# A change to a kernel

A Trainium2 kernel in raw Bass. Each change is traced through the code before it is run; then its result is given, and at the end why.

## The inputs

From the reference program:

~~~python
D_MODEL = 1024
BATCH = 1
SEQ = 1024
DEPTH = 1
DEC_BATCH = 8
DEC_SEQ = 4
PAST_LEN = 512
PAGE_SIZE = 128
N_BRANCH = 4
BRANCH_W = D_MODEL // 4
H_A = 4
HD_A = BRANCH_W // H_A
Q_BLOCK = 128
SB_BIAS_INIT = -8.0
H_B = 4
DK_B = BRANCH_W // H_B
DV_B = BRANCH_W // H_B
CHUNK_B = 64
W_C = BRANCH_W
H_C = 4
CONV_C = 4
RG_C = 8.0
W_D = BRANCH_W
POOL_WINDOWS = (2, 4, 8, 16)
POOL_G = len(POOL_WINDOWS)
POOL_HIST = max(POOL_WINDOWS) - 1
D_FF = 2816
CONV_F = 3
D_PLE = 256
EPS = 1e-6
IN_SIZES = (BRANCH_W,) * 10 + (N_BRANCH * D_MODEL,)
F32 = jnp.float32
kernel_name = 'hybrid_sb_hgrn2_rglru_pool_decoder_step'
~~~

The reference program's inputs, by name, type and shape:

~~~text
x_prompt: float32 [1, 1024, 1024]
x_sample: float32 [8, 4, 1024]
cache_k: float32 [1, 40, 128, 4, 64]
cache_v: float32 [1, 40, 128, 4, 64]
state_hgrn: float32 [1, 8, 4, 64, 64]
state_rglru_h: float32 [1, 8, 256]
state_rglru_conv: float32 [1, 8, 3, 256]
state_pool: float32 [1, 8, 15, 256]
state_ffn_conv: float32 [1, 8, 2, 5632]
page_table: int32 [8, 4]
p_prompt: float32 [1, 1, 1024, 256]
p_sample: float32 [1, 8, 4, 256]
norm_mix: float32 [1, 1024]
w_in: float32 [1, 1024, 6656]
q_norm: float32 [1, 64]
k_norm: float32 [1, 64]
sb_bias: float32 [1, 4]
lb_logits: float32 [1, 256]
hgrn_norm: float32 [1, 64]
conv_c_w: float32 [1, 4, 256]
conv_c_b: float32 [1, 256]
w_rg_a: float32 [1, 4, 64, 64]
b_rg_a: float32 [1, 256]
w_rg_x: float32 [1, 4, 64, 64]
b_rg_x: float32 [1, 256]
lam: float32 [1, 256]
w_pool: float32 [1, 4, 64, 64]
pool_scale: float32 [1, 256]
w_branch: float32 [1, 4, 256, 1024]
w_out: float32 [1, 1024, 1024]
norm_ffn: float32 [1, 1024]
w_up: float32 [1, 1024, 5632]
conv_f_w: float32 [1, 3, 5632]
conv_f_b: float32 [1, 5632]
w_down: float32 [1, 2816, 1024]
norm_ple: float32 [1, 1024]
w_ple_gate: float32 [1, 1024, 1024]
w_ple: float32 [1, 256, 1024]
~~~

## The kernel

This version passes the check below. Parts that the changes do not touch are left out, as marked.

~~~python
from contextlib import ExitStack
import numpy as np
import concourse.bass as bass
from concourse import mybir
F32 = mybir.dt.float32
F32R = mybir.dt.float32r
I32 = mybir.dt.int32
ALU = mybir.AluOpType
ACT = mybir.ActivationFunctionType
ds = bass.ds
P = 128
D = 1024
SEQ = 1024
DB, DL = 8, 4
NS = DB * DL
T = SEQ + NS
KD = D // P
# ... lines 18 to 22 left out
FF = 2816
NF = FF // P
DPLE = 256
KP = DPLE // P
# ... lines 27 to 29 left out
SPAN = T // 3
SPANS = tuple((g * SPAN, SPAN) for g in range(3))
HIST = 15
EXT = HIST + SEQ + DB * (HIST + DL)
XD, GC, GB, QA = range(8, 16, 2)
# ... lines 35 to 42 left out
def table(*entries):
    at, n = {}, 0
    for name, width in entries:
        at[name] = n
# ... lines 47 to 55 left out
LATE = 8 - EARLY
UP = KD // 2
PLE = UP + NF
DOWN_BANKS = (0, 1, 2, 6, 7, 3, 4, 5)
PIECES = 3 * KD
# ... lines 61 to 66 left out
SPLITS = ZB + FILLS
MLO, ULO = SPLITS, SPLITS + 4 * LATE
# ... lines 69 to 72 left out
ITEMS = 4 * NCH + 1
# ... lines 74 to 83 left out
def parts(place):
    first = 0
# ... lines 86 to 90 left out
assert sum(n for _, n in PLACES) == 3 * FILLS
# ... lines 92 to 98 left out
class Link:
    def __init__(self, eng, sem):
        self.eng, self.sem, self.base, self.n = eng, sem, 0, 0
    def __call__(self, *inss):
        for ins in inss:
# ... lines 104 to 106 left out
    def rounds(self, times, body):
        first = self.n
        body(0)
        per = self.n - first
        with self.eng.Fori(1, times) as i:
            self.base, self.n = i * per, first
            body(i)
            assert self.n == first + per
        self.base, self.n = 0, first + times * per
def rounds(eng, times, body):
    body(0)
    with eng.Fori(1, times) as i:
        body(i)
def wait_prior(eng, sem, value):
    if not isinstance(value, int) or value > 0:
        eng.wait_ge(sem, value)
def program(nc, a, o):
    with ExitStack() as ctx:
        def sb(name, shape, dt=F32):
            return ctx.enter_context(nc.sbuf_tensor(name, shape, dt))
        sems = {}
        def S(name):
            if name not in sems:
                sems[name] = ctx.enter_context(nc.semaphore(name))
            return sems[name]
# ... lines 132 to 135 left out
        fpar = sb("fpar", [P, NF, 8])
        small = sb("small", [P, 96])
        pt = sb("pt", [1, DB * PAGES], I32)
        arena_at = -(-nc.sbuf_base // 32) * 32
        H = sb("H", [P, KD, T])
        BIG = sb("BIG", [P, 16 * T + NR])
        assert nc.sbuf_base == arena_at + 4 * (24 * T + NR)
        FH = sb("FH", [P, NF, 2, DB, 2])
        FO = sb("FO", [P, NF, 2, 18])
        Z = BIG[:, 0:16 * T].rearrange("p (c t) -> p c t", c=16)
        R0 = 16 * T
        ps = [ctx.enter_context(nc.psum_tensor(f"ps{s}", [P, 1536], F32)) for s in range(2)]
        pst = [ctx.enter_context(nc.psum_tensor(f"pst{s}", [P, 512], F32)) for s in range(2)]
        gates = nc.dram_tensor("gates", (FILLS, P, T), F32, kind="Internal").ap()
        spill = nc.dram_tensor("spill", (2, P, 2, T), F32, kind="Internal").ap()
        def rounded(name, word, *shape):
            at = arena_at + 4 * (8 * T + word)
            return nc.alloc_sbuf_tensor_at(name, [P, *shape], F32R, offset=at, align_bytes=32)[:]
        def pc(name, j=0, n=1):
            return par[:, PAR[name] + j:PAR[name] + j + n]
        def cc(name, n=P, j=0, p=P):
            return con[0:p, CON[name] + j:CON[name] + j + n]
        class Region:
            def __init__(self, at=0):
                self.at = R0 + at
            def take(self, *shape):
                n = 1
                for s in shape:
                    n *= s
                v = BIG[:, self.at:self.at + n]
                self.at += n
                assert self.at <= R0 + NR, self.at - R0
                names = "abcd"[:len(shape)]
                if len(shape) > 1:
                    v = v.rearrange(f"p ({' '.join(names)}) -> p {' '.join(names)}",
                                    **{x: s for x, s in zip(names, shape)})
                return v
        RING_AT = 16096
        GST_AT = RING_AT + 6 * KD * P
        Hu = Z[:, 0:KD, :]
        xs = Region().take(KD, T)
# ... lines 177 to 193 left out
        FB = r.take(2, T)
        QB = r.take(2, T)
# ... lines 196 to 223 left out
        wTs, wTn = FOf[:, 0:PAST], FOf[0:NS, PAST:PAST + P]
# ... lines 225 to 229 left out
        r = Region()
        MIX = r.take(KD, T)
        at = RING_AT - 5 * T - 2 * KD * P
        assert at >= KD * T
        r = Region(at)
        early = r.take(EARLY, T)
        SIG = r.take(2, T)
        mwb = r.take(2, 4, 2, P)
        assert r.at == R0 + RING_AT
        uraw = r.take(2, KD, P)
        Uh = rounded("Uh", r.at, 2, KD, P)
# ... lines 241 to 259 stand in the diff
            return ps[s].rearrange("p (g t) -> p g t", g=3)[:, :, 0:SPAN]
        def spans(x):
            return (x.rearrange("p o (g t) -> p (o g) t", g=3) if len(x.shape) == 3 else
                    x.rearrange("p (g t) -> p g t", g=3))
        def m_slot(u):
            return u % 2 if u < EARLY else 1
        block = ctx.enter_context(nc.Block())
        @block.sync
        def _(sp):
            sp.dma_start(zw[:, 0], a["wz"][0]).then_inc(S("zk_in0"), 16)
            sp.dma_start(par[:], a["par"]).then_inc(S("params_in"), 16)
            for k in range(KD):
                sp.dma_start(xs[:, k, :], a["x"][k]).then_inc(S(f"x_in{X_SEMS[k]}"), 16)
                if k == KD - 3:
                    sp.dma_start(con[:], a["con"]).then_inc(S(f"x_in{X_SEMS[-1]}"), 16)
# ... lines 275 to 283 left out
            sp.dma_start(fpar[:], a["fpar"]).then_inc(S("tables_in"), 16)
            sp.dma_start(FH[:], a["fhist"]).then_inc(S("tables_in"), 16)
# ... lines 286 to 296 left out
            def z_wait(user):
                sp.wait_ge(S(f"z_free{USERS.index(user) % 2}"), USERS.index(user) // 2 + 1)
# ... lines 299 to 415 left out
            with sp.Fori(1, 4) as i:
                tiles(i, lambda half: outer("wo", i, half))
                for q in range(2):
                    sp.wait_ge(S(f"x_in{q}"), i * 16 + 16)
                    sp.dma_start(X[:, ds(i * 2 + q, 1), :], a["x"][ds(i * 2 + q, 1)].rearrange("o p t -> p o t"))\
                        .then_inc(S(f"x_in{q}"), 16)
            up_weights(0)
            up_weights(1)
            sp.wait_ge(S("n2_h"), 8)
            sp.dma_start(draw, a["wd"][0]).then_inc(S("d_in"), 16)
            with sp.Fori(1, 11) as i:
                up_weights(i * 2)
                sp.wait_ge(S("d_lo"), i)
                sp.dma_start(draw, a["wd"][ds(i, 1)].rearrange("o p k d m -> (o p) k d m")).then_inc(S("d_in"), 16)
# ... lines 430 to 433 left out
            sp.wait_ge(S("d_lo"), NF // 2)
            sp.dma_start(draw, a["wpl"]).then_inc(S("d_in"), 16)
            sp.wait_ge(S("g_ready"), NF)
            sp.dma_start(V, a["pe"]).then_inc(S("pe_in"), 16)
            sp.wait_ge(S("d_added"), 11 * PIECES)
# ... lines 439 to 445 left out
        def _(pe):
            def dense(out, w, rhs, kk, first=True, last=True):
                ins = None
                for k in range(kk):
                    for g, (t0, n) in enumerate(SPANS):
                        ins = nc.tensor.matmul(psb(3 * out + g), w[:, k], rhs[:, k, t0:t0 + n],
                                               start=first and k == 0, stop=last and k == kk - 1)
                return ins
            def whole(out, w, rhs, first=True, last=True):
                for g, (t0, n) in enumerate(SPANS):
                    ins = nc.tensor.matmul(psb(3 * out + g), w, rhs[:, t0:t0 + n], start=first, stop=last)
                return ins
            def fill(p, halves=(0, 1)):
                u, part = divmod(p, 3)
                if 0 in halves:
                    if part == 0:
                        pe.wait_ge(S("w_lo"), ZB + u + 1)
                    if fill_before(p):
                        pe.wait_ge(S("gate_out"), fill_before(p))
                for k in range(4 * halves[0], 4 * halves[-1] + 4):
                    for w, x in ((Uh, Hh), (Uh, Hl), (Ul, Hh)):
                        ins = nc.tensor.matmul(psb(fill_bank(p)), w[:, u % 2, k], x[:, k, part * PART:part * PART + PART],
# ... lines 468 to 482 stand in the diff
                    pe.wait_ge(S("n1_ss"), 8)
                    for g, (t0, n) in enumerate(SPANS):
                        if g == 2:
                            pe.wait_ge(S("n1_ln"), 1)
                        nc.tensor.matmul(pst[g % 2][:, 0:n], cc("mean"), SS[:, t0:t0 + n], start=True, stop=True)\
                            .then_inc(S("norm_sum"), 1)
# ... lines 489 to 493 left out
                    if s or k == KD - 1:
                        ins.then_inc(S("zc_done"), 1)
            def slot_of(user):
                n = USERS.index(user)
                pe.wait_ge(S(f"z_free{n % 2}"), n // 2)
                return n % 2
# ... lines 500 to 506 stand in the diff
                whole(slot_of(user), w, x).then_inc(S("cd_done"), 1)
            def turned_v(n, x):
                for g in range(3):
                    m = 3 * n + g
                    if m >= 2:
                        pe.wait_ge(S("vt_free"), m - 1)
                    for c in range(4 * g, min(4 * g + 4, NCH + 1)):
                        w = P if c < NCH else NS
                        ins = nc.tensor.transpose(pst[m % 2][0:w, (c % 4) * P:(c % 4) * P + P], x[:, c * P:c * P + w],
                                                  cc("ident"))
                    ins.then_inc(S("vt_done"), 1)
            for k in range(KD):
                pe.wait_ge(S("h_lo"), k + 1)
                for s in range(2):
                    if k == 0:
                        slot_of(("XD0", "XD1")[s])
                        pe.wait_ge(S("w_lo"), s + 1)
# ... lines 524 to 719 left out
            for s in range(ITEMS + 2):
# ... lines 721 to 732 left out
                ahead = head_of(s + 2) if s + 2 < ITEMS else None
# ... lines 734 to 747 left out
            pe.sem_inc(S("as_pv"), 1)
            pe.wait_ge(S("as_out"), 3)
            for e in range(2):
                for i in range(2):
                    ins = nc.tensor.transpose(pst[0][:, (2 * e + i) * P:(2 * e + i) * P + P],
                                              osb[:, e * HW + i * P:e * HW + i * P + P], cc("ident"))
            ins.then_inc(S("as_pv"), 1)
            pe.wait_ge(S("a_over"), 2)
            def m_round(i):
                for u in range(8):
# ... lines 758 to 760 left out
                    if u == 4:
                        pe.wait_ge(S("mb_in"), i * 16 + 16)
                    if u >= EARLY:
                        v = u - EARLY
                        pe.wait_ge(S("w_lo"), i * LATE + (MLO + v + 1))
                        if v == 0:
# ... lines 767 to 773 stand in the diff
                        wait_prior(pe, S("m_pfree"), i * 8 + (u - 1))
                    if u >= EARLY or u == 1:
                        wait_prior(pe, S("m_pfree"), i * 8 + (u if u > 1 else 0))
                    if isinstance(i, int) and u == 2:
                        pe.wait_ge(S("c_rows"), 32)
                    if isinstance(i, int) and u == 3:
                        pe.wait_ge(S("d_rows"), 32)
                    dense(m_slot(u), mwb[:, q, n], Z[:, BRANCH_AT[n]:BRANCH_AT[n] + 2, :], 2)\
# ... lines 782 to 803 stand in the diff
                    elif n == 0:
# ... lines 805 to 858 stand in the diff
            link = Link(act, S("act_chain"))
            def rstd(src, dst):
                link(nc.scalar.activation(spans(dst), src, ACT.Ln, bias=epsc))
                return nc.scalar.activation(dst, dst, ACT.Exp, scale=-0.5)
            epsc = small[:, 90:91]
            act.wait_ge(S("lam_steps"), 1)
            for k in range(KD):
                act.wait_ge(S(f"x_in{X_SEMS[k]}"), X_COUNTS[k])
                if k >= 2:
                    act.wait_ge(S("n1_ss"), k - 1)
                nc.scalar.activation(SQ[:, k % 2], xs[:, k, :], ACT.Square).then_inc(S("n1_sq"), 1)
            act.preload_act_table_set("natural_log_exp_and_others")
            for g, (t0, n) in enumerate(SPANS):
                act.wait_ge(S("norm_sum"), g + 1)
                nc.scalar.activation(RS[:, t0:t0 + n], pst[g % 2][:, 0:n], ACT.Ln, bias=epsc).then_inc(S("n1_ln"), 1)
            act.wait_ge(S("n1_ln"), 3)
            nc.scalar.activation(RS, RS, ACT.Exp, scale=-0.5).then_inc(S("norm_rs"), 1)
            act.wait_ge(S("lam_steps"), 2)
            nc.scalar.activation(small[:, 4:6], small[:, 2:4], ACT.Exp, scale=-1.0).then_inc(S("c_exp"), 1)
            for k in range(KD):
                if k == 2:
                    for i in range(2):
                        act.wait_ge(S("zc_done"), KD + i)
                        nc.scalar.activation(spans(XC[:, i]), slab(i), ACT.Copy).then_inc(S(f"z_free{i}"), 1)
                act.wait_ge(S("h_n"), k + 1)
                nc.scalar.activation(Hh[:, k], xs[:, k, :], ACT.Copy).then_inc(S("h_hi"), 1)
            def z_out(user, dst):
                act.wait_ge(S("z_done"), RING.index(user) + 1)
                nc.scalar.activation(spans(dst), slab(USERS.index(user) % 2), ACT.Copy)\
                    .then_inc(S(f"z_free{USERS.index(user) % 2}"), 1)
            def z_wait(user):
                act.wait_ge(S(f"z_free{USERS.index(user) % 2}"), USERS.index(user) // 2 + 1)
            def rates(i):
                if i:
                    act.wait_ge(S("c_scanned"), i)
                for g, (dst, bias) in enumerate(((cR, "b_rg_a"), (cI, "b_rg_x"))):
                    act.wait_ge(S("cd_done"), (1, 5)[i] + g)
                    nc.scalar.activation(spans(dst), slab(g), ACT.Sigmoid, bias=pc(bias, i)).then_inc(S(f"z_free{g}"), 1)
                for g in range(2):
                    z_wait(f"C{i}{g}")
            def decay(i):
                link(nc.scalar.activation(cA, cR, ACT.Exp, scale=small[:, 20 + i:21 + i]))
                nc.scalar.activation(cB, cA, ACT.Square).then_inc(S("c_a"), 1)
                nc.scalar.activation(cR, cR, ACT.Tanh, scale=small[:, 22 + i:23 + i]).then_inc(S("c_a"), 1)
# ... lines 903 to 908 left out
            def turned_v(n):
                for g in range(3):
                    m = 3 * n + g
                    act.wait_ge(S("vt_done"), m + 1)
                    j, t0, nt, w = (n + 2) % 4, 4 * g, (4, 4, 1)[g], (P, P, NS)[g]
# ... lines 914 to 1057 left out
            def turned(s):
                n = head_of(s)
                for g in range(TURNS[s], TURNS[s + 1]):
# ... lines 1061 to 1069 left out
                    nc.scalar.activation(dst, src, ACT.Copy).then_inc(S("a_tfree"), 1)
            for s in range(ITEMS + 3):
# ... lines 1072 to 1075 left out
                if s == SAMPLE_AT + DB + 3:
                    act.wait_ge(S("as_sc"), 1)
                    nc.scalar.activation(sc[:, 0:PAST], ps[0][:, 512:512 + PAST], ACT.Copy).then_inc(S("as_out"), 1)
# ... lines 1079 to 1083 left out
            nc.scalar.activation(osb, ps[0][:, 0:512], ACT.Copy).then_inc(S("as_out"), 1)
            def late_high(i, v):
                act.wait_ge(S(f"uw_in{v % 2}"), i * (16 * LATES[v % 2]) + 16 * (v // 2 + 2))
                nc.scalar.activation(Uh[:, v % 2], uraw[:, v % 2], ACT.Copy).then_inc(S("late_hi"), 1)
            def m_round(i, last=False):
                for u in range(8):
                    if u < EARLY:
                        act.wait_ge(S(f"early_in{min(u, 1)}"), i * 16 + 16)
                    else:
                        act.wait_ge(S("m_gate"), i * LATE + (u - EARLY + 1))
# ... lines 1094 to 1099 left out
                if not last:
# ... lines 1101 to 1106 left out
            rounds(act, 3, m_round)
            m_round(3, True)
            def tile_high(r, half):
                act.wait_ge(S(f"uw_in{half}"), r * 16 + 16 * (4 * LATES[half] + 2))
                nc.scalar.activation(Uh[:, half], uraw[:, half], ACT.Copy).then_inc(S("late_hi"), 1)
            tile_high(0, 0)
            for k in range(KD):
                if k == 2:
# ... lines 1115 to 1136 stand in the diff
                    c = i * 2 + q
# ... lines 1138 to 1158 stand in the diff
                        if q == 1 and half == 0:
# ... lines 1160 to 1168 stand in the diff
            act.preload_act_table_set("natural_log_exp_and_others")
            for q in range(2):
# ... lines 1171 to 1178 stand in the diff
            for q in range(2):
# ... lines 1180 to 1199 stand in the diff
            rounds(act, 3, p_round)
            p_round(3, True)
        @block.vector
        def _(dve):
            v = nc.vector
            link = Link(dve, S("dve_chain"))
            v.memset(small[:, 90:91], EPS).then_inc(S("lam_steps"), 1)
            dve.wait_ge(S("params_in"), 16)
            for k in range(KD):
                dve.wait_ge(S(f"x_in{X_SEMS[k]}"), X_COUNTS[k])
                v.tensor_scalar(Hu[:, k, :], xs[:, k, :], pc("norm_mix", k), None, ALU.mult).then_inc(S("n1_x"), 1)
# ... lines 1211 to 1213 left out
                else:
                    dve.wait_ge(S("n1_ss"), k)
                    v.tensor_tensor(SS, SS, SQ[:, k % 2], ALU.add).then_inc(S("n1_ss"), 1)
# ... lines 1217 to 1219 left out
            dve.wait_ge(S("norm_rs"), 1)
            dve.wait_ge(S("n1_x"), KD)
            def h_norm(k):
                v.tensor_tensor(xs[:, k, :], Hu[:, k, :], RS, ALU.mult).then_inc(S("h_n"), 1)
            def h_low(k):
                dve.wait_ge(S("h_hi"), k + 1)
                dve.wait_ge(S("zc_done"), k + 1 if k < KD - 1 else KD + 1)
                v.tensor_tensor(Hl[:, k], xs[:, k, :], Hh[:, k].bitcast(F32), ALU.subtract).then_inc(S("h_lo"), 1)
# ... lines 1228 to 1251 left out
            for i in range(2):
# ... lines 1253 to 1257 left out
                ys = y[:, SEQ:T].rearrange("p (b t) -> p b t", b=DB)
# ... lines 1259 to 1316 left out
            for i in range(2):
                kk, qq, gg = FB[:, i], QB[:, i], Z[:, GB + i, :]
# ... lines 1319 to 1422 left out
            rs = nrs
# ... lines 1424 to 1476 left out
            dve.sem_inc(S("a_over"), 2)
            def mixed_low(k):
                dve.wait_ge(S("mix_hi"), k + 1)
                v.tensor_tensor(Ml[:, k], MIX[:, k], Hh[:, k].bitcast(F32), ALU.subtract).then_inc(S("mix_lo"), 1)
            def m_round(i, last=False):
                for q in range(2):
                    for n in range(4):
# ... lines 1484 to 1493 left out
                        if n == 0:
                            dve.sem_inc(S("m_added"), 1)
                        elif n < 3:
                            v.tensor_tensor(ACC, ACC, sig, ALU.add).then_inc(S("m_added"), 1)
                            dve.wait_ge(S("m_added"), i * 8 + (u + 1))
                        else:
                            c = i * 2 + q
                            dst = MIX[:, c:c + 1, :] if isinstance(i, int) else MIX[:, ds(c, 1), :]
                            v.tensor_tensor(dst, ACC.rearrange("p (o t) -> p o t", o=1),
                                            sig.rearrange("p (o t) -> p o t", o=1), ALU.add)\
                                .then_inc(S("m_added"), 1)
                            dve.wait_ge(S("m_added"), i * 8 + (u + 1))
                            dve.sem_inc(S("mix_ready"), 1)
            rounds(dve, 3, m_round)
# ... lines 1508 to 1541 stand in the diff
            dve.wait_ge(S("tables_in"), 64)
            def u_round(i):
                for q in range(2):
# ... lines 1545 to 1597 stand in the diff
                    wait_prior(dve, S(f"y_out{q}"), i * 16)
                    x = X[:, c:c + 1, :] if isinstance(i, int) else X[:, ds(c, 1), :]
                    v.tensor_tensor(yout[:, q:q + 1, :], x, sigp[:, q:q + 1, :], ALU.add).then_inc(S("y_ready"), 1)
            rounds(dve, 4, p_round)
        @block.gpsimd
        def _(pool):
            def split(r_):
# ... lines 1605 to 1614 left out
                nc.gpsimd.tensor_copy(Uh[:, s_], uraw[:, s_]).then_inc(S("w_hi"), 1)
                pool.wait_ge(S("w_hi"), r_ + 1)
                nc.gpsimd.tensor_tensor(Ul[:, s_], uraw[:, s_], Uh[:, s_].bitcast(F32), ALU.subtract)\
                    .then_inc(S("w_lo"), 1)
                if r_ + 2 < ZB + FILLS:
                    pool.wait_ge(S("w_lo"), r_ + 1)
# ... lines 1621 to 1624 left out
            def late_low(n, v):
                pool.wait_ge(S("late_hi"), n)
                nc.gpsimd.tensor_tensor(Ul[:, v % 2], uraw[:, v % 2], Uh[:, v % 2].bitcast(F32), ALU.subtract)\
                    .then_inc(S("w_lo"), 1)
# ... lines 1629 to 1632 left out
            def tile_low(r, half):
                pool.wait_ge(S("late_hi"), r * 2 + (4 * LATE + half + 1))
                nc.gpsimd.tensor_tensor(Ul[:, half], uraw[:, half], Uh[:, half].bitcast(F32), ALU.subtract)\
                    .then_inc(S("w_lo"), 1)
# ... lines 1637 to 1660 left out
                    nc.gpsimd.tensor_tensor(Gl, V, Gh.bitcast(F32), ALU.subtract).then_inc(S("g_ready"), 1)
# ... lines 1662 to 1705 left out
def kernel(**inputs):
# ... lines 1707 to 1740 left out
    fpar = np.concatenate([cw, x["conv_f_b"][0].reshape(1, 2, NF, P)], 0).transpose(3, 2, 1, 0).reshape(P, NF, 8)
    fhist = x["state_ffn_conv"][0].reshape(DB, 2, 2, NF, P).transpose(4, 3, 2, 0, 1)
# ... lines 1743 to 1767 left out
    ins = {k[3:]: nc.dram_tensor(k, v.shape, mybir.dt.from_np(v.dtype), kind="ExternalInput").ap()
           for k, v in arrays.items()}
# ... lines 1770 to 1777 left out
    fo = g["ffn_out"].transpose(3, 2, 1, 0).reshape(18, 2 * FF)
# ... lines 1779 to 1791 left out
~~~

## The check

Each version is built for the chip and then run in the instruction-level simulator with its race detector on. The run must end, and the outputs must be finite and agree with the reference within bounds. A version can fail by a data race, a semaphore race, a deadlock, NaN or inf, wrong values, a read of memory that it has not written, or a refusal by the build. The simulator fills memory that was never written with NaN and refuses most reads of bytes that still belong to an earlier tile.

## Change 1, to the kernel above

~~~diff
--- before.py
+++ after.py
@@ -241,19 +241,35 @@
         Ul = rounded("Ul", r.at + 2 * KD * P, 2, KD, P)
         ACC = Region(r.at - R0 + 4 * KD * P).take(T)
         Hh, Hl = rounded("Hh", -8 * T, KD, T), rounded("Hl", 0, KD, T)
-        X = Z[:, 0:KD, :]
-        r = Region(at)
-        r.take(2, KD, P)
-        nSQ, nSS, nRS, ntmp = r.take(T), r.take(T), r.take(T), r.take(2, T)
+        X, raw = Z[:, 0:KD, :], Z[:, KD:2 * KD, :]
         Ml = rounded("Ml", R0, KD, T)
         Fl = rounded("Fl", 8 * T, KD, T)
+        Nh = rounded("Nh", R0 + KD * T, KD - 1, T)
+        Nh7 = rounded("Nh7", R0 + RING_AT + 6 * KD * P, T)
+        assert KD * T + (KD - 1) * T <= RING_AT
+        def nh(c):
+            return Nh[:, c] if c < KD - 1 else Nh7
+        nSS, nSQ, nSQ7 = ACC, raw[:, KD - 1], Region().take(T)
+        class Spare:
+            def __init__(self):
+                self.at = 0
+            def take(self, *shape):
+                n = 1
+                for s in shape:
+                    n *= s
+                v = H[:].rearrange("p k t -> p (k t)")[:, self.at:self.at + n]
+                self.at += n
+                assert self.at <= KD * T
+                names = "abcd"[:len(shape)]
+                return v if len(shape) == 1 else v.rearrange(f"p ({' '.join(names)}) -> p {' '.join(names)}",
+                                                             **{x: s for x, s in zip(names, shape)})
         Gh, Gl = rounded("Gh", R0, 2, T), rounded("Gl", R0 + 2 * T, 2, T)
         Dh, Dl = rounded("Dh", R0 + 4 * T, 2, KD, P), rounded("Dl", R0 + 4 * T + 2 * KD * P, 2, KD, P)
         assert 4 * T + 4 * KD * P <= at
-        draw = Region(at).take(2, KD, P)
-        V = Region(at + 2 * KD * P).take(2, T)
-        dSQ, dSS, dRS = ntmp[:, 0], ntmp[:, 1], nRS
-        sigp, yout = V, Region(at + 2 * KD * P + 2 * T).take(2, T)
+        sp_ = Spare()
+        draw, V, Y, nRS, dSQ = sp_.take(2, KD, P), sp_.take(2, T), sp_.take(2, T), sp_.take(T), sp_.take(T)
+        dSS, sigp, yout = Y[:, 1], V, Y
+        fhist = small[:, 0:32]
         def psb(b):
             return ps[b // 3][:, (b % 3) * 512:(b % 3) * 512 + SPAN] if b < 6 else pst[b - 6][:, 0:SPAN]
         def slab(s):
@@ -468,15 +484,20 @@
                                                start=(k == 0 and w is Uh and x is Hh), stop=(k == KD - 1 and w is Ul))
                 if 1 in halves:
                     ins.then_inc(S("gate_done"), 1)
-            def dense3(out, w, x, kk, ready=None):
+            def dense3(out, w, x, kk, ready=None, between=None):
                 for k in range(kk):
                     if ready is not None:
                         pe.wait_ge(S(ready[0]), ready[1] + k + 1)
                     for wp, xp in ((0, 0), (0, 1), (1, 0)):
                         for g, (t0, n) in enumerate(SPANS):
-                            ins = nc.tensor.matmul(psb(3 * out + g), w[wp][:, k], x[xp][:, k, t0:t0 + n],
+                            ins = nc.tensor.matmul(psb(3 * out + g), w[wp][:, k], x[xp][k][:, t0:t0 + n],
                                                    start=(k == 0 and wp == xp), stop=(k == kk - 1 and wp == 1))
+                    if between is not None and k == between[0]:
+                        between[1]()
                 return ins
+            def chunks(x):
+                return [x[:, k] for k in range(x.shape[1])]
+            normed_x = ([nh(k) for k in range(KD)], chunks(Fl))
             for k in range(KD):
                 if k == KD - 2:
                     pe.wait_ge(S(f"x_in{X_SEMS[-1]}"), X_COUNTS[-1])
@@ -500,7 +521,7 @@
             def block_z(user):
                 r = RING.index(user)
                 pe.wait_ge(S("w_lo"), r + 1)
-                dense3(slot_of(user), (Uh[:, r % 2], Ul[:, r % 2]), (Hh, Hl), KD)\
+                dense3(slot_of(user), (Uh[:, r % 2], Ul[:, r % 2]), (chunks(Hh), chunks(Hl)), KD)\
                     .then_inc(S("z_done"), 1)
             def unit(user, w, x, ready):
                 pe.wait_ge(S("cd_ready"), ready)
@@ -767,7 +788,7 @@
                             pe.wait_ge(S("m_pfree"), i * 8 + EARLY)
                         else:
                             pe.wait_ge(S("m_sig"), i * 8 + u)
-                        dense3(0, (Uh[:, v % 2], Ul[:, v % 2]), (Hh, Hl), KD).then_inc(S("m_gate"), 1)
+                        dense3(0, (Uh[:, v % 2], Ul[:, v % 2]), (chunks(Hh), chunks(Hl)), KD).then_inc(S("m_gate"), 1)
                     elif u == 0:
                         wait_prior(pe, S("m_sig"), i * 8)
                     else:
@@ -782,22 +803,24 @@
                         .then_inc(S("m_proj"), 1)
             rounds(pe, 4, m_round)
             pe.wait_ge(S("m_sig"), 32)
-            def o_round(i):
-                for q in range(2):
-                    pe.wait_ge(S("w_lo"), i * 2 + (ULO + q + 1))
-                    if q or not isinstance(i, int):
-                        wait_prior(pe, S("r_added"), i * 2 + (q - 1) if not isinstance(i, int) else 0)
-                    dense3(q, (Uh[:, q], Ul[:, q]), (Hh, Ml), KD,
-                           ("mix_lo", 0) if q == 0 and isinstance(i, int) else None).then_inc(S(f"u_done{q}"), 1)
-            rounds(pe, 4, o_round)
-            pe.wait_ge(S("r_ss"), 8)
-            whole(0, cc("mean"), nSS).then_inc(S("norm_sum"), 1)
-            pe.wait_ge(S("norm_rs"), 2)
+            for c in range(KD):
+                q = c % 2
+                pe.wait_ge(S("w_lo"), ULO + c + 1)
+                if c >= 2:
+                    pe.wait_ge(S("r_added"), c - 1)
+                dense3(q, (Uh[:, q], Ul[:, q]), (chunks(Hh), chunks(Ml)), KD, ("mix_lo", 0) if c == 0 else None)\
+                    .then_inc(S(f"u_done{q}"), 1)
+            pe.wait_ge(S("r_added"), KD - 1)
+            pe.wait_ge(S("r_ss"), KD - 1)
+            whole(0, cc("mean"), nSS, last=False).then_inc(S("norm_sum"), 1)
+            def last_square():
+                pe.wait_ge(S("r_sq"), KD)
+                whole(0, cc("mean"), nSQ7, first=False).then_inc(S("norm_sum"), 1)
             def down(i):
                 pe.wait_ge(S("d_lo"), i + 1)
-                freed = (i * 2 + 3) if not isinstance(i, int) or i < 10 else 22
-                for n in range(PIECES):
-                    d, (t0, m) = n // 3, SPANS[n % 3]
+                last = isinstance(i, int) and i == 10
+                freed = 22 if last else (i * 2 + 3)
+                def start(n):
                     b = DOWN_BANKS[n % 8]
                     if n >= 8:
                         pe.wait_ge(S("d_added"), i * PIECES + (n - 7))
@@ -805,54 +828,78 @@
                         pe.wait_ge(S("u_free0"), freed)
                     elif b == 3:
                         pe.wait_ge(S("u_free1"), freed)
-                    for k in range(2):
-                        if n == 0:
-                            pe.wait_ge(S("g_ready"), i * 2 + (k + 1))
-                        for w, x in ((Dh, Gh), (Dh, Gl), (Dl, Gh)):
-                            ins = nc.tensor.matmul(psb(b), w[:, k, d], x[:, k, t0:t0 + m],
-                                                   start=(k == 0 and w is Dh and x is Gh), stop=(k == 1 and w is Dl))
-                    ins.then_inc(S("d_done"), 1)
+                def half(n, k):
+                    d, (t0, m) = n // 3, SPANS[n % 3]
+                    b = DOWN_BANKS[n % 8]
+                    if n == 0:
+                        pe.wait_ge(S("g_ready"), i * 2 + (k + 1))
+                    for w, x in ((Dh, Gh), (Dh, Gl), (Dl, Gh)):
+                        ins = nc.tensor.matmul(psb(b), w[:, k, d], x[:, k, t0:t0 + m],
+                                               start=(k == 0 and w is Dh and x is Gh), stop=(k == 1 and w is Dl))
+                    if k == 1:
+                        ins.then_inc(S("d_done"), 1)
+                ahead = 8 if last else 0
+                for n in range(ahead):
+                    start(n)
+                    half(n, 0)
+                for n in range(ahead):
+                    half(n, 1)
+                for n in range(ahead, PIECES):
+                    start(n)
+                    half(n, 0)
+                    half(n, 1)
             def u_round(i):
                 first = isinstance(i, int) and i == 0
                 for q in range(2):
                     for half in range(2):
                         pe.wait_ge(S("w_lo"), i * 4 + (ULO + 2 * UP + 2 * q + half + 1))
-                        if q == 0:
-                            wait_prior(pe, S(f"u_free{half}"), i * 2)
+                        if first and q == 0:
+                            if half == 0:
+                                pe.wait_ge(S("r_added"), KD)
+                            else:
+                                pe.wait_ge(S("n1_ln"), 4)
+                        elif q == 0:
+                            pe.wait_ge(S(f"u_free{half}"), i * 2)
                         elif first:
-                            pe.wait_ge(S(f"u_free{half}"), 1)
+                            pe.wait_ge(S(f"u_free{1 - half}"), 1)
                         else:
                             last = max(n for n in range(PIECES) if DOWN_BANKS[n % 8] // 3 == half)
                             pe.wait_ge(S("d_added"), i * PIECES + (last + 1 - PIECES))
-                        dense3(half, (Uh[:, half], Ul[:, half]), (Hh, Fl), KD,
-                               ("n2_h", 0) if first and q == half == 0 else None).then_inc(S(f"u_done{half}"), 1)
+                        first_block = first and q == half == 0
+                        dense3(1 - half if first and q == 0 else half, (Uh[:, half], Ul[:, half]), normed_x, KD,
+                               ("n2_h", 0) if first_block else None, (5, last_square) if first_block else None)\
+                            .then_inc(S(f"u_done{half}"), 1)
                     if q == 0 and not first:
                         down(i - 1)
             rounds(pe, 11, u_round)
             down(10)
-            pe.wait_ge(S("r_ss"), 15)
-            whole(0, cc("mean"), dSS, last=False)
-            pe.wait_ge(S("r_sq"), 16)
-            whole(0, cc("mean"), dSQ, first=False).then_inc(S("norm_sum"), 1)
-            pe.wait_ge(S("norm_rs"), 3)
-            pe.wait_ge(S("g_ready"), NF + 1)
+            def final_sums():
+                pe.wait_ge(S("d_added"), 11 * PIECES)
+                pe.wait_ge(S("r_ss"), 2 * KD - 2)
+                pe.wait_ge(S("r_sq"), 2 * KD)
+                for g, (t0, n) in enumerate(SPANS):
+                    if g == 2:
+                        pe.wait_ge(S("n1_ln"), 5)
+                    nc.tensor.matmul(pst[g % 2][:, 0:n], cc("mean"), dSS[:, t0:t0 + n], start=True, stop=False)
+                    nc.tensor.matmul(pst[g % 2][:, 0:n], cc("mean"), dSQ[:, t0:t0 + n], start=False, stop=True)\
+                        .then_inc(S("norm_sum"), 1)
             def embedding(i, q):
                 pe.wait_ge(S("d_lo"), i * 2 + (NF // 2 + q + 1))
                 if q or not isinstance(i, int):
                     pe.wait_ge(S("p_efree"), i * 2 + q)
-                dense3(1, (Dh[:, :, q], Dl[:, :, q]), (Gh, Gl), KP).then_inc(S(f"u_done{q}"), 1)
+                else:
+                    pe.wait_ge(S("g_ready"), NF + 1)
+                dense3(1, (Dh[:, :, q], Dl[:, :, q]), (chunks(Gh), chunks(Gl)), KP).then_inc(S(f"u_done{q}"), 1)
             def p_round(i):
                 first = isinstance(i, int)
                 for q in range(2):
-                    if first and q == 0:
-                        embedding(i, q)
                     pe.wait_ge(S("w_lo"), i * 2 + (ULO + 2 * PLE + q + 1))
                     if q or not first:
                         pe.wait_ge(S("p_gfree"), i * 2 + q)
-                    dense3(0, (Uh[:, q], Ul[:, q]), (Hh, Fl), KD, ("n2_h", KD) if first and q == 0 else None)\
-                        .then_inc(S("p_gate"), 1)
-                    if q or not first:
-                        embedding(i, q)
+                    first_block = first and q == 0
+                    dense3(0, (Uh[:, q], Ul[:, q]), normed_x, KD, ("n2_h", KD) if first_block else None,
+                           (KD - 1, final_sums) if first_block else None).then_inc(S("p_gate"), 1)
+                    embedding(i, q)
             rounds(pe, 4, p_round)
         @block.scalar
         def _(act):
@@ -1115,22 +1162,27 @@
                     tile_high(0, 1)
                 act.wait_ge(S("mix_ready"), k + 1)
                 nc.scalar.activation(Hh[:, k], MIX[:, k], ACT.Copy).then_inc(S("mix_hi"), 1)
-            def o_squares(i):
-                for q in range(2):
-                    act.wait_ge(S(f"u_done{q}"), i + 1)
-                    tile_high(i + 1, q)
-                    act.wait_ge(S("r_added"), i * 2 + (q + 1))
-                    src = X[:, i * 2 + q:i * 2 + q + 1, :] if isinstance(i, int) else X[:, ds(i * 2 + q, 1), :]
-                    wait_prior(act, S("r_ss"), i * 2 + q)
-                    nc.scalar.activation(nSQ.rearrange("p (o t) -> p o t", o=1), src, ACT.Square)\
-                        .then_inc(S("r_sq"), 1)
-            rounds(act, 4, o_squares)
+            def spread(c, scale, done):
+                link(nc.scalar.activation(raw[:, c], X[:, c], ACT.Copy, scale=pc(scale, c)))
+                if done == 0 and c == KD - 1:
+                    act.wait_ge(S("norm_sum"), 4)
+                nc.scalar.activation(nh(c), raw[:, c], ACT.Copy).then_inc(S("n_hi"), 1)
+            for c in range(KD):
+                q = c % 2
+                act.wait_ge(S(f"u_done{q}"), c // 2 + 1)
+                if c < KD - 1:
+                    tile_high(c // 2 + 1, q)
+                act.wait_ge(S("r_added"), c + 1)
+                if c:
+                    act.wait_ge(S("r_ss"), c)
+                spread(c, "norm_ffn", 0)
+                nc.scalar.activation(nSQ if c < KD - 1 else nSQ7, X[:, c], ACT.Square).then_inc(S("r_sq"), 1)
             act.preload_act_table_set("natural_log_exp_and_others")
-            act.wait_ge(S("norm_sum"), 4)
-            rstd(slab(0), nRS).then_inc(S("norm_rs"), 1)
-            for k in range(KD):
-                act.wait_ge(S("split_raw"), k + 1)
-                nc.scalar.activation(Hh[:, k], ntmp[:, k % 2], ACT.Copy).then_inc(S("split_hi"), 1)
+            tile_high(UP, 1)
+            act.wait_ge(S("norm_sum"), 5)
+            link(nc.scalar.activation(spans(nRS), slab(0), ACT.Ln, bias=epsc))
+            act.sem_inc(S("n1_ln"), 1)
+            nc.scalar.activation(nRS, nRS, ACT.Exp, scale=-0.5).then_inc(S("norm_rs"), 1)
             act.wait_ge(S("tables_in"), 64)
             def u_round(i, last=False):
                 def at(x, q):
@@ -1138,21 +1190,23 @@
                     return x[:, c:c + 1] if isinstance(i, int) else x[:, ds(c, 1)]
                 for q in range(2):
                     for half in range(2):
-                        act.wait_ge(S(f"u_done{half}"), i * 2 + (UP + q + 1))
+                        act.wait_ge(S(f"u_free{half}"), i * 2 + (q + 1))
                         if half == 0:
                             if q or not isinstance(i, int) or i:
                                 act.wait_ge(S("g_ready"), i * 2 + q)
                             fp = small[:, 64:72]
-                            link(nc.scalar.activation(fp.rearrange("p (o e) -> p o e", o=1), at(fpar, q), ACT.Copy))
-                        src = slab(half)
-                        nc.scalar.activation(spans(V[:, half]), src, ACT.Identity, scale=fp[:, 4 * half + 2:4 * half + 3],
+                            link(nc.scalar.activation(fp.rearrange("p (o e) -> p o e", o=1), at(fpar, q), ACT.Copy),
+                                 nc.scalar.activation(fhist.rearrange("p (o e) -> p o e", o=1),
+                                                      at(FH[:].rearrange("p c h b t -> p c (h b t)"), q), ACT.Copy))
+                        src = Y[:, half]
+                        nc.scalar.activation(V[:, half], src, ACT.Identity, scale=fp[:, 4 * half + 2:4 * half + 3],
                                              bias=fp[:, 4 * half + 3:4 * half + 4]).then_inc(S("u_tap"), 1)
                         fo = at(FO, q)[:, :, half, :]
-                        nc.scalar.activation(fo[:, :, 0:2], src[:, 2:3, SPAN - NS - 2:SPAN - NS],
+                        nc.scalar.activation(fo[:, :, 0:2], src[:, SEQ - 2:SEQ].rearrange("p (o e) -> p o e", o=1),
                                              ACT.Copy).then_inc(S(f"u_read{half}"), 1)
                         nc.scalar.activation(
                             fo[:, :, 2:18].rearrange("p o (b e) -> p (o b) e", b=DB),
-                            src[:, 2, SPAN - NS:SPAN].rearrange("p (b t) -> p b t", b=DB)[:, :, 2:4], ACT.Copy)\
+                            src[:, SEQ:T].rearrange("p (b t) -> p b t", b=DB)[:, :, 2:4], ACT.Copy)\
                             .then_inc(S(f"u_read{half}"), 1)
                         if not (last and q):
                             tile_high(i * 2 + (UP + q + 1), half)
@@ -1160,9 +1214,9 @@
                             act.wait_ge(S("d_in"), i * 16 + 16)
                             wait_prior(act, S("d_done"), i * PIECES)
                             nc.scalar.activation(Dh, draw, ACT.Copy).then_inc(S("d_hi"), 1)
-                    act.wait_ge(S("u_free0"), i * 2 + (q + 1))
+                    act.wait_ge(S("u_tapped"), i * 2 + (q + 1))
                     nc.scalar.activation(V[:, 0], V[:, 0], ACT.Gelu_apprx_tanh).then_inc(S("u_gelu"), 1)
-                    act.wait_ge(S("split_raw"), i * 2 + (KD + q + 1))
+                    act.wait_ge(S("split_raw"), i * 2 + (q + 1))
                     nc.scalar.activation(Gh[:, q], V[:, 0], ACT.Copy).then_inc(S("split_hi"), 1)
             link.rounds(10, u_round)
             u_round(10, True)
@@ -1171,8 +1225,9 @@
                 tile_high(PLE, q)
             for d in range(KD):
                 act.wait_ge(S("d_added"), 10 * PIECES + 3 * (d + 1))
+                spread(d, "norm_ple", KD)
                 if d:
-                    act.wait_ge(S("r_ss"), 8 + d)
+                    act.wait_ge(S("r_ss"), KD - 1 + d)
                 nc.scalar.activation(dSQ, X[:, d, :], ACT.Square).then_inc(S("r_sq"), 1)
             act.wait_ge(S("d_in"), 16 * (NF // 2 + 1))
             act.wait_ge(S("d_done"), 11 * PIECES)
@@ -1180,20 +1235,20 @@
                 nc.scalar.activation(Dh[:, :, q:q + 1], draw[:, :, q:q + 1], ACT.Copy).then_inc(S("d_hi"), 1)
             act.wait_ge(S("pe_in"), 16)
             nc.scalar.activation(Gh, V, ACT.Copy).then_inc(S("mix_hi"), 1)
-            act.wait_ge(S("norm_sum"), 5)
-            rstd(slab(0), dRS).then_inc(S("norm_rs"), 1)
-            for k in range(KD):
-                act.wait_ge(S("split_raw"), NF + KD + k + 1)
-                nc.scalar.activation(Hh[:, k], ntmp[:, k % 2], ACT.Copy).then_inc(S("split_hi"), 1)
+            for g, (t0, n) in enumerate(SPANS):
+                act.wait_ge(S("norm_sum"), 6 + g)
+                nc.scalar.activation(nRS[:, t0:t0 + n], pst[g % 2][:, 0:n], ACT.Ln, bias=epsc).then_inc(S("n1_ln"), 1)
+            act.wait_ge(S("n1_ln"), 7)
+            nc.scalar.activation(nRS, nRS, ACT.Exp, scale=-0.5).then_inc(S("norm_rs"), 1)
             def p_round(i, last=False):
                 for q in range(2):
                     act.wait_ge(S("p_gate"), i * 2 + (q + 1))
-                    if not isinstance(i, int) or i:
-                        act.wait_ge(S("y_ready"), i * 2 + (q - 1))
-                    nc.scalar.activation(spans(sigp[:, q]), slab(0), ACT.Sigmoid).then_inc(S("p_gfree"), 1)
                     if not last:
                         act.wait_ge(S(f"uw_in{q}"), i * 16 + 16 * (4 * LATES[q] + PLE + 3))
                         nc.scalar.activation(Uh[:, q], uraw[:, q], ACT.Copy).then_inc(S("late_hi"), 1)
+                    act.wait_ge(S("p_gfree"), i * 2 + (q + 1))
+                    nc.scalar.activation(sigp[:, q], sigp[:, q], ACT.Sigmoid).then_inc(S("p_sig"), 1)
+                    if not last:
                         act.wait_ge(S(f"u_done{q}"), i + (PLE + 1))
                         src = draw[:, :, q + 2:q + 3] if isinstance(i, int) else draw[:, :, ds(i * 2 + (q + 2), 1)]
                         nc.scalar.activation(Dh[:, :, q:q + 1], src, ACT.Copy).then_inc(S("d_hi"), 1)
@@ -1508,34 +1563,22 @@
             m_round(3, True)
             for k in range(2, KD):
                 mixed_low(k)
-            link(v.memset(nSS, 0.0))
-            def o_round(i):
-                for q in range(2):
-                    c = i * 2 + q
-                    x = X[:, c:c + 1, :] if isinstance(i, int) else X[:, ds(c, 1), :]
-                    dve.wait_ge(S(f"x_in{q}"), i * 16 + 32)
-                    dve.wait_ge(S(f"u_done{q}"), i + 1)
-                    v.tensor_tensor(spans(x), spans(x), slab(q), ALU.add)\
-                        .then_inc(S("r_added"), 1)
-                    dve.wait_ge(S("r_sq"), i * 2 + (q + 1))
-                    v.tensor_tensor(nSS, nSS, nSQ, ALU.add).then_inc(S("r_ss"), 1)
-                    dve.wait_ge(S("r_ss"), i * 2 + (q + 1))
-            rounds(dve, 4, o_round)
-            dve.wait_ge(S("norm_rs"), 2)
-            def normed(scale, rs, chunks, splits):
-                def raw(k):
-                    if k >= 2:
-                        dve.wait_ge(S("n2_h"), chunks + k - 1)
-                    v.scalar_tensor_tensor(ntmp[:, k % 2], X[:, k, :], pc(scale, k), rs, ALU.mult, ALU.mult)\
-                        .then_inc(S("split_raw"), 1)
-                raw(0)
-                for k in range(KD):
-                    if k < KD - 1:
-                        raw(k + 1)
-                    dve.wait_ge(S("split_hi"), splits + k + 1)
-                    v.tensor_tensor(Fl[:, k], ntmp[:, k % 2], Hh[:, k].bitcast(F32), ALU.subtract)\
-                        .then_inc(S("n2_h"), 1)
-            normed("norm_ffn", nRS, 0, 0)
+            def low(c, done):
+                dve.wait_ge(S("n_hi"), done + c + 1)
+                v.tensor_tensor(Fl[:, c], raw[:, c], nh(c).bitcast(F32), ALU.subtract).then_inc(S("n2_h"), 1)
+            for c in range(KD):
+                q = c % 2
+                dve.wait_ge(S(f"x_in{q}"), 16 * (c // 2) + 32)
+                dve.wait_ge(S(f"u_done{q}"), c // 2 + 1)
+                v.tensor_tensor(spans(X[:, c]), spans(X[:, c]), slab(q), ALU.add).then_inc(S("r_added"), 1)
+                low(c, 0)
+                if c < KD - 1:
+                    dve.wait_ge(S("r_sq"), c + 1)
+                    if c == 0:
+                        v.tensor_copy(nSS, nSQ).then_inc(S("r_ss"), 1)
+                    else:
+                        dve.wait_ge(S("r_ss"), c)
+                        v.tensor_tensor(nSS, nSS, nSQ, ALU.add).then_inc(S("r_ss"), 1)
             def add_down(n):
                 x = X[:, n // 3, (n % 3) * SPAN:(n % 3) * SPAN + SPAN]
                 v.tensor_tensor(x, x, psb(DOWN_BANKS[n % 8]), ALU.add).then_inc(S("d_added"), 1)
@@ -1545,53 +1588,65 @@
                     c = i * 2 + q
                     fp = small[:, 64:72]
                     for half in range(2):
+                        dve.wait_ge(S(f"u_done{half}"), i * 2 + (UP + q + 1))
+                        if q or not isinstance(i, int):
+                            dve.wait_ge(S(f"u_read{half}"), i * 4 + 2 * q)
+                        elif half == 0:
+                            dve.wait_ge(S("norm_rs"), 2)
+                        y, x = V[:, half], Y[:, half]
+                        v.tensor_tensor(spans(x), slab(1 - half if isinstance(i, int) and q == 0 else half), spans(nRS),
+                                        ALU.mult).then_inc(S(f"u_free{half}"), 1)
                         dve.wait_ge(S("u_tap"), i * 4 + (2 * q + half + 1))
-                        dve.wait_ge(S(f"u_read{half}"), i * 4 + (2 * q + 2))
-                        y, x = V[:, half], slab(half)
                         w0, w1 = fp[:, 4 * half:4 * half + 1], fp[:, 4 * half + 1:4 * half + 2]
-                        ys = y[:, SEQ:T].rearrange("p (b t) -> p b t", b=DB)
-                        xs = x[:, 2, SPAN - NS:SPAN].rearrange("p (b t) -> p b t", b=DB)
+                        ys, xs = y[:, SEQ:T].rearrange("p (b t) -> p b t", b=DB), x[:, SEQ:T].rearrange("p (b t) -> p b t", b=DB)
+                        fh = fhist.rearrange("p (h b t) -> p h b t", h=2, b=DB)[:, half]
                         def tap(w, back):
-                            y2 = y[:, back:back + 2 * SPAN].rearrange("p (g t) -> p g t", g=2)
-                            ye = y[:, back + 2 * SPAN:SEQ]
-                            return (v.scalar_tensor_tensor(y2, x[:, 0:2, :], w, y2, ALU.mult, ALU.add),
-                                    v.scalar_tensor_tensor(ye, x[:, 2, 0:SPAN - NS - back], w, ye, ALU.mult, ALU.add))
-                        fh = (FH[:, c, half] if isinstance(i, int) else
-                              FH[:, ds(c, 1), half].rearrange("p o b t -> p (o b) t"))
-                        link(*tap(w1, 1),
+                            return v.scalar_tensor_tensor(y[:, back:SEQ], x[:, 0:SEQ - back], w, y[:, back:SEQ], ALU.mult,
+                                                          ALU.add)
+                        link(tap(w1, 1),
                              v.scalar_tensor_tensor(ys[:, :, 1:], xs[:, :, 0:3], w1, ys[:, :, 1:], ALU.mult, ALU.add),
                              v.scalar_tensor_tensor(ys[:, :, 0:1], fh[:, :, 1:2], w1, ys[:, :, 0:1], ALU.mult,
                                                     ALU.add))
-                        link(*tap(w0, 2),
+                        link(tap(w0, 2),
                              v.scalar_tensor_tensor(ys[:, :, 2:], xs[:, :, 0:2], w0, ys[:, :, 2:], ALU.mult, ALU.add),
                              v.scalar_tensor_tensor(ys[:, :, 0:2], fh, w0, ys[:, :, 0:2], ALU.mult, ALU.add))
-                        dve.sem_inc(S(f"u_free{half}"), 1)
+                        if half == 0:
+                            dve.sem_inc(S("u_tapped"), 1)
                     if q == 0 and not isinstance(i, int):
                         for n in range(PIECES):
                             dve.wait_ge(S("d_done"), i * PIECES + (n + 1 - PIECES))
                             add_down(n)
                     dve.wait_ge(S("u_gelu"), i * 2 + (q + 1))
                     v.tensor_tensor(V[:, 0], V[:, 0], V[:, 1], ALU.mult).then_inc(S("split_raw"), 1)
-                    dve.wait_ge(S("split_hi"), i * 2 + (KD + q + 1))
+                    dve.wait_ge(S("split_hi"), i * 2 + (q + 1))
                     v.tensor_tensor(Gl[:, q], V[:, 0], Gh[:, q].bitcast(F32), ALU.subtract)\
                         .then_inc(S("g_ready"), 1)
             link.rounds(11, u_round)
-            link(v.memset(dSS, 0.0))
+            def square_sum(d):
+                dve.wait_ge(S("r_sq"), KD + d + 1)
+                if d == 0:
+                    v.tensor_copy(dSS, dSQ).then_inc(S("r_ss"), 1)
+                else:
+                    dve.wait_ge(S("r_ss"), KD - 1 + d)
+                    v.tensor_tensor(dSS, dSS, dSQ, ALU.add).then_inc(S("r_ss"), 1)
+            dve.wait_ge(S("u_read1"), 44)
             for d in range(KD):
                 for n in range(3 * d, 3 * d + 3):
                     dve.wait_ge(S("d_done"), 10 * PIECES + n + 1)
                     add_down(n)
-                if d < KD - 1:
-                    dve.wait_ge(S("r_sq"), 8 + d + 1)
-                    if d:
-                        dve.wait_ge(S("r_ss"), 8 + d)
-                    v.tensor_tensor(dSS, dSS, dSQ, ALU.add).then_inc(S("r_ss"), 1)
-            dve.wait_ge(S("norm_rs"), 3)
-            normed("norm_ple", dRS, KD, NF + KD)
+                if d:
+                    low(d - 1, KD)
+                    square_sum(d - 1)
+            low(KD - 1, KD)
             def p_round(i):
                 for q in range(2):
                     c = i * 2 + q
-                    dve.wait_ge(S("p_gfree"), i * 2 + (q + 1))
+                    if isinstance(i, int) and q == 0:
+                        dve.wait_ge(S("g_ready"), NF + 1)
+                        dve.wait_ge(S("norm_rs"), 3)
+                    dve.wait_ge(S("p_gate"), i * 2 + (q + 1))
+                    v.tensor_tensor(spans(sigp[:, q]), slab(0), spans(nRS), ALU.mult).then_inc(S("p_gfree"), 1)
+                    dve.wait_ge(S("p_sig"), i * 2 + (q + 1))
                     dve.wait_ge(S(f"u_done{q}"), i + (PLE + 1))
                     v.tensor_tensor(spans(sigp[:, q]), spans(sigp[:, q]), slab(1), ALU.mult).then_inc(S("p_efree"), 1)
                     dve.wait_ge(S("p_efree"), i * 2 + (q + 1))
~~~

### Trace

1. The diff in order, without judgement.
 - Buffers: `raw = Z[:, 8:16]` shares bytes with `Fl`. `Nh` (7 chunks) sits at R0+8T and `Nh7` at RING_AT+6*KD*P. `nSS` is ACC, `nSQ` is raw[7], `nSQ7` is at R0. `draw, V, Y, nRS, dSQ` move into H, and `fhist` is small[:, 0:32].
 - PE: `dense3` takes chunk lists and a `between` hook. The o loop is unrolled. The mean sum is split into `nSS` and `nSQ7`. `down(10)` runs 8 pieces ahead. u_round swaps slabs on its first trip. `final_sums` uses pst 0 and 1 inside the first p block.
 - ACT: `spread` writes raw and nh; taps read Y; the sigmoid works in place in V. Semaphores: n_hi, r_sq, n1_ln 4 to 7, u_tapped, p_sig.
 - DVE: `low`, multiplication by nRS on the slabs, taps from Y, `square_sum`, and the p_round multiply.

2. Space. Nh ends at 8T+7T = 15840, below RING_AT 16096. Spare takes 2048+6*1056 = 8384 of 8448. Dl ends at 4*1056+4096 = 8320, below Nh at 8448. Each fits.

3. Does `Nh7` destroy `nSS`? Both lie at RING_AT+6144. ACT at c=7 has `act.wait_ge(S("norm_sum"), 4)` before writing nh(7). PE raises norm_sum from 3 to 4 on the last matmul reading nSS. PE needs r_ss 7, which DVE gives at c=6, so there is no cycle. nSQ is raw[7]: `spread(7)` follows r_ss 7, so the square for c=6 is already consumed. nSQ7 covers Ml[0], and ACT first waits u_done1 at 4, which ends the o loop's reads.

4. Is `low` safe in place? raw[c] is read by ACT before n_hi c+1, and DVE then writes the same elements as Fl[c]. ACT's raw write is separated from its own read by `link`. Scaling by rs after the matmul is algebraically right, since rs varies only with the column.

5. H reuse: Hh is last read by PE at c=7. The draw DMA waits n2_h 8, which follows n_hi 8 and u_done1 4. nRS is written after norm_sum 5, later in PE order. Y and V follow u_done0 5.

6. First trip of u_round. Half 0 writes slab 1 after r_added 8. Half 1 writes slab 0 after n1_ln 4, raised once the Ln has read slab 0. The open mean group in banks 0-2 is closed by `last_square` after k=5, while the block uses banks 3-5. At q=1 half 0 uses slab 0, which half 1 held, and waits `u_free{1 - half}`; half 1 is symmetric. DVE picks `slab(1 - half ...)` only for i=0, q=0. At i=1, q=0 waits u_free 2, the count after round 0. down(0) waits u_free 3, given after round 1 q=0.

7. Taps. DVE rewrites Y[half] after u_read{half} at i*4+2q: 0, 2, 4, ..., 42. ACT adds two per visit, giving 44 in all, and `dSS` waits 44. fhist and fp are rewritten after g_ready i*2+q, beyond the previous taps. The shapes [P,1,32] and [P,8,2] agree. Gelu waits u_tapped, raised after the linked taps of half 0. split_raw and split_hi lose the KD offset on both sides.

8. `down(10)`: the eight ahead pieces use banks 0,1,2,6,7,3,4,5, all different, so open groups do not clear one another. g_ready 21 and then 22 are waited at n=0. Piece n>=8 waits d_added 240+n-7, so piece 23 waits 256, meaning pieces 0 to 15 are added.

9. The final norm counts. spread(d) waits d_added 240+3(d+1), when all u blocks that read Fl and Nh are past. r_ss runs 8 to 14 and r_sq 9 to 16; the PE waits 14 and 16 match. n1_ln reaches 5 at the first Ln, so the pst 0 reuse waits correctly. dSS is consumed before yout[1], because p_gate follows it.

10. What frees slab 0 for the first p block? It runs `dense3(0, ...)` into banks 0, 1, 2, with `("n2_h", KD)`. At k=0 the waits are w_lo ULO+2*PLE+1 and n2_h 9. `p_gfree` is waited only when `q or not first`. The wait `d_added` 11*PIECES stands in `final_sums`, which runs after k=7. The old code waited r_ss 15, r_sq 16, norm_rs 3 and g_ready NF+1 before this block; all have gone or moved later.

11. Which pieces are in those banks? DOWN_BANKS[n % 8] gives 0,1,2 for n=16,17,18. DVE reads them in `add_down(16)` and `add_down(17)` at d=5 and `add_down(18)` at d=6. n2_h 9 comes from `low(0, KD)` at d=1, after only pieces 0 to 5 are added. PE's own last wait, at piece 23, covers pieces 0 to 15. So n2_h 9 is already met when PE leaves down(10), and the first start=True matmuls overwrite banks 0, 1, 2 with pieces 16, 17, 18 unordered against DVE's reads.

12. Could w_lo close it? ACT does `tile_high(PLE, q)` before the d loop, so late_hi for that tile comes early, and its weights must arrive without waiting on the last additions. The Pool lines placing `tile_low` for it are left out. Were it queued behind the embedding split, w_lo would be late; nothing printed shows that. ACT's order and the per-chunk n2_h wait suggest it is early.

13. How does it show? Before piece 18 is added, DVE has `low(4, KD)` and `square_sum(4)`, which wait on ACT's three passes for d=4. PE has only piece 23 left and can reach bank 2 first. Even when PE is later, no semaphore orders the pair. The Trainium skill's PSUM page calls a TensorE write against a VectorE read of one bank and quadrant a collision that the chip does not arbitrate. The PE start also replaces an unread partial sum.

14. p_round otherwise: V as sigp is written after g_ready NF+1 and norm_rs 3, and p_efree guards slab 1. The slab 1 banks hold pieces 21 to 23, but the embedding follows final_sums with its d_added 264, so only slab 0 is exposed.

15. Weighing: the earlier buffer reuses close on printed lines. The first p block writing banks 0-2 while pieces 16-18 await addition is unordered, and the race detector would meet it before any output comparison. The remaining doubt is the unseen Pool order.

Verdict before the run: it fails with a data race (chance of passing: 14 in 100).

### Result

The version failed with a data race.

~~~text
PsumBankConflict: PSUM bank conflict (core 0): PE WRITE(ps0) and the earlier DVE READ(ps0) both use PSUM bank 0, partitions 0-31, and nothing orders them: the earlier instruction is DVE instruction #1124 and engine PE is only synchronized with DVE instructions through #1123.
Prior Instruction I-10660 : DVE TensorTensor wait:S[d_done]>=257 out=[dt.float32@BIG_set+5632:[[40328, 128], [1, 352]]] in=[dt.float32@BIG_set+5632:[[40328, 128], [1, 352]], dt.float32@ps0_set:[[1536, 128], [1, 352]]] op=AluOpType.add  update:S[d_added]++1
Current Instruction I-7278 :  PE Matmult wait:S[n2_h]>=9 out=[dt.float32@ps0_set:[[1536, 128], [1, 352]]] in=[dt.float32r@Nh_55_set:[[7392, 128], [1, 352]], dt.float32r@Uh_49_set:[[2048, 128], [1, 128]]] start_tensor_calc=True stop_tensor_calc=False tile_size=(128, 128) tile_position=(0, 0) 
~~~

## Trying a fix

Steps 10 and 11 found this. DVE #1124, waiting `d_done` 257 (240+16+1), is `add_down(16)` on bank 0. PE waits only `w_lo` and `n2_h` 9 at the gate block before its start=True matmul. The gate block needs pieces 16, 17 and 18 added: `d_added` 10 * PIECES + 19, or 259, before its first matmul.

~~~diff
--- before.py
+++ after.py
@@ -898,4 +898,6 @@
                         pe.wait_ge(S("p_gfree"), i * 2 + q)
                     first_block = first and q == 0
+                    if first_block:
+                        pe.wait_ge(S("d_added"), 10 * PIECES + 19)
                     dense3(0, (Uh[:, q], Ul[:, q]), normed_x, KD, ("n2_h", KD) if first_block else None,
                            (KD - 1, final_sums) if first_block else None).then_inc(S("p_gate"), 1)
~~~

Count 259 is reached when `add_down(18)` completes, so every DVE read of banks 0, 1 and 2 precedes the gate block; pieces 21 to 23 stay behind `final_sums`. DVE reaches that addition through ACT's `spread` and squares, none of which needs `p_gate`, so no cycle is seen. Later increments come from DVE in order. The main risk is a second fault hidden behind this one, in the final norm or the left-out Pool and DMA lines. Chance of passing: 85 in 100.

The patched version passed the check.

The run confirms the wait at 259; the patched version was not run on a chip. It cures the fault. Banks 0 and 1 alone need only 257 and 258, but all three are written within chunk 0. The wait gives up some overlap: `add_down(18)` follows `low(4, KD)`, so `n2_h` already stands at 13 and only chunks 5 to 7 can still be waited for one by one.

## Why change 1 failed

The deciding rule is in the message and in the Trainium skill's PSUM page: a TensorE write and a VectorE read of one bank and quadrant must be ordered. A chip would be exposed too: an overlap raises `PSUM_COLLISION`, and an early `start=True` write replaces an unread sum.

Before the change, `whole(0, cc("mean"), dSS, last=False)` was the first write to these banks. It waited `r_ss` 15, which implies every add through d=6, pieces 0 to 20.

The trace in hindsight. The verdict was right, and steps 10 and 11 decided it. In step 9, the `p_gate` that guards `yout[1]` is count 2, which the second gate block raises after `final_sums` in PE order. Count 1 is attached to a matmul before `final_sums` and would not guard it. Step 12 rested on left-out Pool lines and inferred that `w_lo` comes early. The message settles that doubt: whatever `w_lo` brings, it does not order PE after the add of piece 16. The patched version's pass shows that the closed suspicions in steps 3 to 9, and the slab 1 reuse of step 14, raise nothing in the simulator.

To carry over. When a reduction that first reused some PSUM banks is moved later, take the waits that stood before it and check, piece by piece, that the block now writing those banks first still waits for every read of them. A semaphore for the operands' readiness, such as `n2_h`, need not cover the last bank reads.
